# A change to a kernel

A Trainium2 kernel in Tile. Each change is traced through the code before it is run; then its result is given, and at the end why.

## The inputs

From the reference program:

~~~python
D_MODEL = 1024
BATCH = 1
SEQ = 1024
DEPTH = 1
CHUNK = 64
N_MEM = 256
NORM_EPS = 1e-6
RW_HEAD = 64
RW_HEADS = D_MODEL // RW_HEAD
RW_WIDTH = RW_HEADS * RW_HEAD
RW_DECAY_RANK = 64
RW_ICLR_RANK = 64
RW_GATE_RANK = 160
RW_LN_EPS = 64e-5
RW_COLS = 3 * RW_WIDTH + RW_DECAY_RANK + RW_ICLR_RANK + RW_GATE_RANK
RW_SPLITS = (RW_WIDTH, 2 * RW_WIDTH, 3 * RW_WIDTH,
             3 * RW_WIDTH + RW_DECAY_RANK,
             3 * RW_WIDTH + RW_DECAY_RANK + RW_ICLR_RANK)
HG_KEY = 128
HG_HEADS = D_MODEL // HG_KEY
HG_VAL = D_MODEL // HG_HEADS
HG_WIDTH = HG_HEADS * HG_KEY
HG_VWIDTH = HG_HEADS * HG_VAL
HG_COLS = 2 * HG_WIDTH + 2 * HG_VWIDTH
HG_SPLITS = (HG_WIDTH, 2 * HG_WIDTH, 2 * HG_WIDTH + HG_VWIDTH)
GATE_COLS = 2 * D_MODEL
IN_COLS = RW_COLS + HG_COLS + GATE_COLS
XA_HEADS = 4
XA_HEAD = D_MODEL // XA_HEADS
D_FF = ((8 * D_MODEL + 3 * 256 - 1) // (3 * 256)) * 256
kernel_name = 'rwkv7_hgrn2_griffin_merge_block'
_drawn_inputs = setup_inputs
def setup_inputs(seed: int = 0) -> dict:
    key = jax.random.key(seed)
    ks = iter(jax.random.split(key, 32))
    L, D = DEPTH, D_MODEL
    def nrm(shape, scale):
        return scale * jax.random.normal(next(ks), shape, jnp.float32)
    def gain(shape):
        return 1.0 + nrm(shape, 0.02)
    return {
        'x': nrm((BATCH, SEQ, D), 1.0),
        'mem': nrm((BATCH, N_MEM, D), 1.0),
        'norm_mix_g': gain((L, D)),
        'w_in': nrm((L, D, IN_COLS), D ** -0.5),
        'rw_mu': jax.random.uniform(next(ks), (L, RW_COLS), jnp.float32),
        'rw_w0': -1.0 + nrm((L, RW_WIDTH), 0.5),
        'rw_w2': nrm((L, RW_DECAY_RANK, RW_WIDTH), 0.5 * RW_DECAY_RANK ** -0.5),
        'rw_a0': nrm((L, RW_WIDTH), 0.1),
        'rw_a2': nrm((L, RW_ICLR_RANK, RW_WIDTH), 0.5 * RW_ICLR_RANK ** -0.5),
        'rw_g2': nrm((L, RW_GATE_RANK, RW_WIDTH), RW_GATE_RANK ** -0.5),
        'rw_k_k': 0.85 + nrm((L, RW_WIDTH), 0.02),
        'rw_k_a': gain((L, RW_WIDTH)),
        'rw_r_k': nrm((L, RW_HEADS, RW_HEAD), 0.1),
        'rw_ln_w': gain((L, RW_WIDTH)),
        'rw_ln_b': nrm((L, RW_WIDTH), 0.02),
        'hg_lb_logits': nrm((L + 1, HG_WIDTH), 0.5),
        'hg_norm_g': gain((L, HG_VAL)),
        'w_out': nrm((L, D, D), D ** -0.5),
        'norm_xa_g': gain((L, D)),
        'norm_mem_g': gain((L, D)),
        'xa_wq': nrm((L, D, D), D ** -0.5),
        'xa_wk': nrm((L, D, D), D ** -0.5),
        'xa_wv': nrm((L, D, D), D ** -0.5),
        'xa_wo': nrm((L, D, D), D ** -0.5),
        'norm_ffn_g': gain((L, D)),
        'ffn_w1': nrm((L, D, D_FF), D ** -0.5),
        'ffn_w3': nrm((L, D, D_FF), D ** -0.5),
        'ffn_w2': nrm((L, D_FF, D), D_FF ** -0.5),
        'norm_final_g': gain((D,)),
    }
def setup_inputs(seed=0):
    import zlib
    import numpy as np
    out = dict(_drawn_inputs(seed))
    spreads = {}
    factors = {'norm_mix_g': 3.561,
     'rw_w2': 2.93,
     'rw_a0': 3.72,
     'rw_k_k': 64.0,
     'rw_k_a': 8.0,
     'rw_ln_w': 64.0,
     'rw_ln_b': 64.0,
     'hg_lb_logits': 2.853,
     'hg_norm_g': 21.666,
     'norm_xa_g': 8.0,
     'norm_mem_g': 8.0,
     'norm_ffn_g': 22.387,
     'norm_final_g': 7.475}
    for name, (base, spread) in spreads.items():
        noise = np.random.default_rng([zlib.crc32(name.encode()), seed]).standard_normal(out[name].shape)
        drawn = base * np.exp(spread * noise) if base else spread * noise
        out[name] = __import__('jax').numpy.asarray(drawn.astype(out[name].dtype))
    for name, factor in factors.items():
        out[name] = (out[name] * factor).astype(out[name].dtype)
    return out
~~~

## The kernel

This version passes the check below. Parts that the changes do not touch are left out, as marked.

~~~python
import math
from contextlib import ExitStack
from itertools import chain
import concourse.bass as bass
import concourse.tile as tile
from concourse import mybir
from concourse.masks import make_identity
from concourse._compat import with_exitstack
F32 = mybir.dt.float32
F32R = mybir.dt.float32r
AF = mybir.ActivationFunctionType
ALU = mybir.AluOpType
# ... lines 13 to 15 left out
P = 128
D = 1024
S = 1024
KT = D // P
# ... lines 20 to 27 left out
class Pace:
# ... lines 29 to 33 left out
        self.held = set()
# ... lines 35 to 39 left out
        pace = self
        class Ring:
            def tile(self, shape, dtype, **kw):
                t = pool.tile(shape, dtype, **kw)
                b = kw.get("bufs", bufs)
                ring = pace.rings.setdefault((name, kw.get("tag", kw["name"])), (b, []))[1]
                if len(ring) >= b:
                    pace.place[t.name] = pace.used.get(ring[-b], 0.0)
                ring.append(t.name)
                return t
# ... lines 50 to 57 left out
    def hold(self, t):
        self.held.add(t.name)
        return t
    def drop(self, *ts):
        for t in ts:
            self.held.remove(t.name)
# ... lines 64 to 69 left out
        return func is not None and not any(func in self.SETS[i] for i in self.tables)
    def queues(self, nc):
        pace = self
# ... lines 73 to 157 left out
def tile_trunk(ctx, tc, x, mem, norm_mix_g, w_in, rw_mu, rw_w0, rw_w2, rw_a0, rw_a2, rw_g2,
# ... lines 159 to 184 left out
        at = 0
# ... lines 186 to 214 left out
    nc.gpsimd.memset(keep, 1.0)
    for b in (0, 64):
        for e, op in ((0, ALU.is_gt), (1, ALU.is_ge)):
            nc.gpsimd.affine_select(out=keep[b:b + 64, e, :], in_=keep[b:b + 64, e, :], compare_op=op,
                                    fill=0.0, base=0, pattern=[[1, 64]], channel_multiplier=-1)
    hsum = const.tile([P, P], F32, name="hsum")
    nc.gpsimd.memset(hsum, 0.0)
    nc.gpsimd.memset(hsum[0:64, 0:64], 1.0)
    nc.gpsimd.memset(hsum[64:128, 64:128], 1.0)
    def vc(name, i=0):
        if name == "mix":
            return GM[:, i:i + 1]
        return VC[:, VI[name] + i:VI[name] + i + 1]
    def vd(base, i=0):
        return VD[:, base + i:base + i + 1]
    OM_MU, NKK, OM_KA, LB, OM_LB = 0, 27, 35, 43, 51
    def rstd(dst, ss, tmp, n, inv, eps):
        nc.vector.tensor_scalar(tmp, ss, inv, eps, op0=ALU.mult, op1=ALU.add)
        nc.gpsimd.tensor_tensor(dst, tmp, nhalf[:, 0:n], op=ALU.pow)
    def split(hi, lo, src, hi_eng="act", lo_eng="pool"):
        if hi_eng == "act":
            nc.scalar.activation(hi, src, AF.Copy)
        else:
            nc.vector.tensor_copy(hi, src)
        e = nc.gpsimd if lo_eng == "pool" else nc.vector
        e.tensor_tensor(lo, src, hi.bitcast(F32), op=ALU.subtract)
    def load_split(pool, src, k0, n, hi, lo, step, bufs, alt=False, tag="wraw", **eng):
        s3 = src.rearrange("(k p) c -> p k c", p=P)
        kt = s3.shape[1]
        for k in range(0, kt, step):
            raw = pool.tile([P, step, n], F32, tag=tag, name="wraw", bufs=bufs)
            nc.sync.dma_start(out=raw, in_=s3[:, k:k + step, :])
            if alt:
                eng = dict(lo_eng=("pool", "dve")[k // step % 2])
            split(hi[:, k0 + k:k0 + k + step, :], lo[:, k0 + k:k0 + k + step, :], raw, **eng)
    def mm3(ps, ah, al, bh, bl, first, last):
        nc.tensor.matmul(ps, ah, bh, start=first, stop=False)
        nc.tensor.matmul(ps, ah, bl, start=False, stop=False)
        nc.tensor.matmul(ps, al, bh, start=False, stop=last)
    def normalize(src, pool, junk=None):
        n = len(src)
        ss = pool.tile([P, 3, 8], F32, tag="ss", name="ss", bufs=2)
        if junk is None:
            junk = pool.tile([P, D], mybir.dt.bfloat16, tag="junk", name="junk", bufs=1)
        for i in range(n):
            nc.scalar.activation(junk, src[i], AF.Square, accum_out=ss[:, 0, i:i + 1])
        rstd(ss[:, 2, 0:n], ss[:, 0, 0:n], ss[:, 1, 0:n], n, 1.0 / D, EPS)
        for i in range(n):
            nc.vector.tensor_scalar(src[i], src[i], ss[:, 2, i:i + 1], None, op0=ALU.mult)
    def transpose_split(src, g, hi, lo, tsl, psp, tag="tr", k0=0, kn=KT):
        n = len(src)
        for k in range(k0, k0 + kn):
            pt = psp.tile([P, HALF], F32, tag=tag, name="pt")
            for i in range(n):
                nc.tensor.transpose(pt[:, i * P:(i + 1) * P], src[i][:, k * P:(k + 1) * P], ident)
            h, l, pt = hi[:, k - k0, tsl], lo[:, k - k0, tsl], pt[:, 0:n * P]
            if g is None:
                nc.scalar.activation(h, pt, AF.Copy)
                nc.vector.tensor_tensor(l, pt, h.bitcast(F32), op=ALU.subtract)
            else:
                nc.scalar.activation(h, pt, AF.Copy, scale=vc(g, k))
                nc.vector.scalar_tensor_tensor(l, pt, vc(g, k), h.bitcast(F32), op0=ALU.mult, op1=ALU.subtract)
    def load_tokens(pool, src, t0, n):
        ts4 = []
        for i in range(t0, t0 + n):
            t = pool.tile([P, D], F32, tag="h", name="tok")
            nc.sync.dma_start(out=t, in_=src[i * P:(i + 1) * P, :])
            ts4.append(t)
        return ts4
    def scratch(name, shape):
        return dram.tile(shape, F32, name=name)
    yd = scratch("y_d", [KT, NHALF, P, HALF])
    ard = scratch("ar_d", [8, NHALF, P, 8, P])
    bkd = scratch("bk_d", [8, NHALF, P, 8, P])
    vd_ = scratch("v_d", [S, D])
    zd = scratch("z_d", [2, S // P, P, HALF])
    gd = scratch("g_d", [KT, NHALF, P, HALF])
    yad = scratch("ya_d", [2, 2, 2, 4, 32, S])
    sad = scratch("sa_d", [KT, NHALF, P, HALF])
    sbd = scratch("sb_d", [KT, NHALF, P, HALF])
# ... lines 295 to 301 stand in the diff
    upool = mix.enter_context(tpool(name="upool", bufs=1))
    uh = upool.tile([P, KT, S], F32R, name="uh")
    ul = upool.tile([P, KT, S], F32R, name="ul")
    eLall = upool.tile([P, 8, NHALF, 8], F32, name="eLall")
    wpool = mix.enter_context(tpool(name="w_in", bufs=2))
    def load_w(col, n=P, ring=None):
        hi = wpool.tile([P, KT, P], F32R, tag="whi", name="whi")
        lo = wpool.tile([P, KT, P], F32R, tag="wlo", name="wlo")
        pool, how = (ring, dict(bufs=4, tag="v", lo_eng="dve")) if ring else (wpool, dict(bufs=2, alt=True))
        load_split(pool, w_in[0, :, col:col + n], 0, n, hi[:, :, 0:n], lo[:, :, 0:n], 4, **how)
        return hi, lo
    U8 = mybir.dt.uint8
    C = 64
    rst = const.tile([P, HALF], mybir.dt.bfloat16, name="rst128")
    gnc = const.tile([P, 1], F32, name="gnc")
    mk = {h: const.tile([P, C], U8, name=f"mk{h}") for h in (0, 4, 8)}
    def hgrn_constants(pool):
        nc.gpsimd.memset(rst, 1.0)
        nc.gpsimd.memset(rst.rearrange("p (c t) -> p c t", t=C)[:, :, 0:1], 0.0)
        nc.sync.dma_start(out=gnc, in_=hg_norm_g[0].unsqueeze(1))
        nc.gpsimd.tensor_scalar(gnc, gnc, 0.125, None, op0=ALU.mult)
        same = {}
        for m in (1, 8, 4):
            d = same[m] = pool.tile([P, C], F32, name=f"same{m}")
            nc.gpsimd.memset(d, 1.0)
            for b in (0, C):
                if m == 1:
                    nc.gpsimd.affine_select(out=d[b:b + C, :], in_=d[b:b + C, :], compare_op=ALU.is_ge, fill=0.0, base=0,
                                            pattern=[[1, C]], channel_multiplier=-1)
                else:
                    d3 = d[b:b + C, :].rearrange("p (b t) -> p b t", t=m)
                    nc.gpsimd.affine_select(out=d3, in_=d3, compare_op=ALU.is_ge, fill=0.0, base=0,
                                            pattern=[[-m, C // m], [0, m]], channel_multiplier=1)
                    nc.gpsimd.affine_select(out=d3, in_=d3, compare_op=ALU.is_ge, fill=0.0, base=m - 1,
                                            pattern=[[m, C // m], [0, m]], channel_multiplier=-1)
            yield
        diff = pool.tile([P, C], F32, name="diff")
        nc.vector.tensor_tensor(mk[0], same[4], same[1], op=ALU.mult)
        nc.vector.tensor_tensor(diff, same[8], same[4], op=ALU.subtract)
        nc.vector.tensor_tensor(mk[4], diff, same[1], op=ALU.mult)
        nc.vector.tensor_scalar(diff, same[8], -1.0, 1.0, op0=ALU.mult, op1=ALU.add)
        nc.vector.tensor_tensor(mk[8], diff, same[1], op=ALU.mult)
        for _ in unit_blocks():
            yield
    tri = const.tile([P, 16, 16], mybir.dt.bfloat16, name="tri")
    hm = const.tile([P, 2, 16], F32, name="hm")
    lo16 = const.tile([P, 16], U8, name="lo16")
    Yd = const.tile([P, 8, 32], F32, name="Yd")
    def unit_blocks():
        sel = nc.gpsimd.affine_select
        nc.gpsimd.memset(tri, 1.0)
        sel(out=tri, in_=tri, compare_op=ALU.is_gt, fill=0.0, base=0, pattern=[[-1, 16], [1, 16]], channel_multiplier=0)
        yield
        nc.gpsimd.memset(hm, 1.0)
        for b in range(0, P, 32):
            r = hm[b:b + 32]
            sel(out=r[:, 0, :], in_=r[:, 0, :], compare_op=ALU.is_ge, fill=0.0, base=15, pattern=[[0, 16]],
                channel_multiplier=-1)
            sel(out=r[:, 1, :], in_=r[:, 1, :], compare_op=ALU.is_ge, fill=0.0, base=-16, pattern=[[0, 16]],
                channel_multiplier=1)
        nc.gpsimd.tensor_copy(lo16, hm[:, 1, :])
        yield
        nc.gpsimd.memset(Yd, 0.0)
        for b in range(0, P, 32):
            r = Yd[b:b + 32]
            sel(out=r, in_=r, compare_op=ALU.not_equal, fill=1.0, base=0, pattern=[[0, 8], [1, 32]],
                channel_multiplier=-1)
        yield
    def project_fm(pool, w, h, n=P, tag="proj"):
        ps = pool.tile([P, HALF], F32, tag=tag, name="pproj")
        sl = slice(h * HALF, (h + 1) * HALF)
        for k in range(KT):
            mm3(ps[0:n, :], w[0][:, k, 0:n], w[1][:, k, 0:n], uh[:, k, sl], ul[:, k, sl], k == 0, k == KT - 1)
        return ps
    def project_tm(ps, w, i):
        ts_ = slice(i * P, (i + 1) * P)
        for k in range(KT):
            mm3(ps, uh[:, k, ts_], ul[:, k, ts_], w[0][:, k, :], w[1][:, k, :], k == 0, k == KT - 1)
    def rw_prep(rctx):
        cp = rctx.enter_context(tpool(name="rp_c", bufs=1))
# ... lines 382 to 414 left out
        ahead, tiles = [], {}
# ... lines 416 to 582 left out
        def gate_weights(c):
            cs = slice(c * HALF, (c + 1) * HALF)
            raw = fp.tile([P, HALF], F32, tag="k", name="g2r", bufs=4)
            nc.sync.dma_start(out=raw, in_=rw_g2[0, 0:128, cs])
            gh = fp.tile([P, HALF], F32R, tag="g2h", name="g2h", bufs=1)
            gl = fp.tile([P, HALF], F32R, tag="g2l", name="g2l", bufs=1)
            split(gh, gl, raw)
            raw = fp.tile([P, HALF], F32, tag="k", name="g2r", bufs=4)
            for a in range(3):
                nc.sync.dma_start(out=raw[32 * a:32 * a + 32, :], in_=rw_g2[0, 128:160, cs])
            g3 = fp.tile([P, HALF], F32R, tag="g2s", name="g2s", bufs=1)
            nc.scalar.activation(g3[0:96, :], raw[0:96, :], AF.Copy)
            nc.vector.tensor_tensor(g3[64:96, :], raw[64:96, :], g3[64:96, :].bitcast(F32), op=ALU.subtract)
# ... lines 596 to 629 left out
    def mixing(mctx):
        pace = Pace()
        gp = pace.pool(mctx, tpool, name="hg_f", bufs=1)
        jp = pace.pool(mctx, tpool, name="rc_j", bufs=2)
# ... lines 634 to 653 left out
        at = 0
# ... lines 655 to 696 left out
        def bkt(n, BK):
            yield on("DVE", BK)
            BKT = BKTs[n] = pace.hold(jp.tile([P, 8, P], F32, tag="BKT", name="BKT"))
# ... lines 700 to 708 left out
            pace.drop(BKT)
# ... lines 710 to 714 left out
        def job(n):
# ... lines 716 to 727 left out
            for b, c4 in enumerate((slice(0, 4), slice(4, 8))):
                yield pe(BK, AR, first=PERIOD * n, room=W2,
                         cond=lambda: n < 1 or ((n < 2 or (steps[n - 2] >= 6 and ("py", n - 2) in flags)) and ("Ad", n - 1) in flags))
                if b == 0:
                    SR = jp.tile([P, 8, 2, 64], F32, tag="SR", name="SR")
                    BS = jp.tile([P, 8, 64], F32, tag="BS", name="BS")
# ... lines 734 to 739 left out
                for psc in pscs:
                    pace.hold(psc)
                for hh in range(2):
# ... lines 743 to 747 left out
                    pace.drop(psc)
# ... lines 749 to 792 left out
            py = pace.hold(pw.tile([P, 8, 16], F32, tag="w", name="py1"))
# ... lines 794 to 801 left out
            pace.drop(py)
# ... lines 803 to 806 left out
            pu = pace.hold(pw.tile([P, 2, 8, 32], F32, tag="w", name="pu1"))
# ... lines 808 to 821 left out
            pace.drop(pu)
            yield pe(TT, BS, room=W1, prio=-1)
            py = pace.hold(pw.tile([P, 8, 32], F32, tag="w", name="py2"))
# ... lines 825 to 834 left out
            pace.drop(py)
            yield pe(Y, U, room=W1, prio=-1)
            pu = pace.hold(pw.tile([P, 8, 32], F32, tag="w", name="pu2"))
# ... lines 838 to 845 left out
            pace.drop(pu)
# ... lines 847 to 849 left out
            Z = states[n]
            for c in range(2):
                yield pe(Z, AR, SR, prio=-2, cond=lambda: n == 0 or steps[n - 1] >= 7)
                if c == 0:
                    po = po_.tile([P, 4, 2, 64], F32, tag="o", name="po")
                    if i == 0:
                        for hh in range(2):
                            nc.vector.memset(Z[H[hh], 0::2, hh, :], 0.0)
                last = i == 7 and c == 1
                eL = eLall[:, j0:j0 + 4, h, c0 + c:c0 + c + 1].to_broadcast([P, 4, 64])
                for jj in range(4):
                    for hh in range(2):
                        nc.tensor.matmul(pr[H[hh], jj, :], AR[:, 2 * jj + c, 3 * hh, :], Z[:, 2 * jj + c, hh, :],
# ... lines 863 to 865 left out
                for jj in range(4):
                    for hh in range(2):
                        nc.tensor.matmul(po[H[hh], jj, c, :], AR[:, 2 * jj + c, 1 + hh, :],
                                         Z[:, 2 * jj + c, hh, :], start=jj == 0, stop=False)
                steps[n] += 1
                if not last:
                    yield on("POOL", Z, prio=-2)
                    Se = fp.tile([P, 4, 64], F32, tag="Se", name="Se")
                    for hh in range(2):
                        either(0.5).tensor_tensor(Se[H[hh]], Z[H[hh], c::2, hh, :], eL[H[hh]], op=ALU.mult)
# ... lines 876 to 879 left out
                for hh in range(2):
                    nc.scalar.activation(Z[H[hh], c::2, hh, :], pa[H[hh]], AF.Copy)
                steps[n] += 1
                yield pe(Z, BKTs[n], prio=-2, cond=lambda: ("BKT", n) in flags and (c == 0 or last or n + 1 in states))
                if not last:
                    for jj in range(4):
                        for hh in range(2):
                            nc.tensor.matmul(pS[H[hh], jj, :], BKTs[n][:, 2 * jj + c, H[hh]], Z[:, 2 * jj + c, hh, :],
                                             start=True, stop=True)
                for jj in range(4):
                    for hh in range(2):
                        nc.tensor.matmul(po[H[hh], jj, c, :], SR[:, 2 * jj + c, hh, :], Z[:, 2 * jj + c, hh, :],
                                         start=False, stop=jj == 3)
                if not last:
                    nc.vector.tensor_tensor(pS, pS, eL, op=ALU.mult)
                    to = Z[:, 1::2, :, :] if c == 0 else states[n + 1][:, 0::2, :, :]
# ... lines 896 to 946 left out
        def values(n, i, j0):
            yield on("SP", room=((jp, "Z", 1),), cond=lambda: n < 2 or steps[n - 2] >= 6)
            Z = states[n] = jp.tile([P, 8, 2, 64], F32, tag="Z", name="Z")
            v5 = vd_[i * P:(i + 1) * P, j0 * P:(j0 + 4) * P].rearrange("(c p) (j q f) -> p j c q f", p=64, q=2, f=64)
            for hh in range(2):
                for c in range(2):
                    nc.sync.dma_start(out=Z[H[1 - hh], c::2, hh, :], in_=v5[:, :, c, hh, :])
# ... lines 954 to 968 left out
        def spill(j, h, what, t):
            if j == NU - 1:
                kept[what, h] = t
            else:
                nc.sync.dma_start(out=(sad if what == "s" else sbd)[j, h], in_=t)
                pace.drop(t)
            ready(j, h, what)
        kept, pending, merged = {}, [], []
        def last_merge(j, h):
# ... lines 978 to 980 left out
            pace.drop(yb)
            yield on("POOL", y)
            nc.gpsimd.dma_start(out=yd[j, h], in_=y)
            pace.drop(y)
        late = lambda: steps[NJ - 1] >= 7 and at >= SLOTS * 2 * NW - 0
        def merges(e, q, pool, tags, bufs, name, when):
# ... lines 987 to 989 left out
            while True:
# ... lines 991 to 997 left out
                t = lambda n, shape, name: pace.hold(pool.tile(shape, F32, tag=tags[n], name=name, bufs=bufs))
# ... lines 999 to 1007 left out
                pace.drop(ya)
# ... lines 1009 to 1014 left out
                pace.drop(yb)
                yield on(e, y)
                q.dma_start(out=yd[j, h], in_=y)
                pace.drop(y)
                locks.discard(name)
        always = lambda: True
        T = lambda name: pace.hold(gp.tile([P, HALF], F32, tag="t", name=name, bufs=2))
        TD = lambda name: pace.hold(gp.tile([P, HALF], F32, tag="td", name=name, bufs=3))
        M_ = lambda name: pace.hold(gp.tile([P, HALF], F32, tag="m", name=name, bufs=4))
# ... lines 1024 to 1029 left out
        def ev_k(j, h, ps):
# ... lines 1031 to 1033 left out
            pace.drop(ps)
# ... lines 1035 to 1038 left out
        def ev_q(j, h, ps):
# ... lines 1040 to 1045 left out
            pace.drop(t, ps)
            flags.add(("q", j, h))
        def ev_s(j, h, ps):
# ... lines 1049 to 1052 left out
            s = X[j]["sb", h] = pace.hold(B2("sb"))
            nc.vector.scalar_tensor_tensor(s, t, 1.0, ps, op0=ALU.add, op1=ALU.mult)
            pace.drop(t, ps)
        def ev_g(j, h, ps):
# ... lines 1057 to 1059 left out
            pace.drop(ps)
            yield on("DVE", t, s)
            nc.vector.scalar_tensor_tensor(s, t, 1.0, s, op0=ALU.add, op1=ALU.mult)
            pace.drop(t)
            flags.add(("sb", j, h))
        def ev(name):
            def f(j, h, ps):
# ... lines 1067 to 1069 left out
                pace.drop(ps)
# ... lines 1071 to 1083 left out
        def ivt(j):
            yield pe(cond=lambda: ("it", j, 0) in flags and hstate.get("done", 0) >= NHALF * j)
            iv = X[j]["iv"] = gp.tile([P, 8, P], F32, tag="iv", name="iv")
            for h in range(NHALF):
# ... lines 1088 to 1090 left out
                pt = pace.hold(pw.tile([P, 4, P], F32, tag="w", name="piv"))
                for i in range(4):
                    nc.tensor.transpose(pt[:, i, :], it[:, i * P:(i + 1) * P], ident)
                pace.drop(it)
                yield on("ACT", pt, prio=-1)
                act(iv[:, 4 * h:4 * h + 4, :], pt, AF.Copy)
                pace.drop(pt)
                flags.add(("iv", j, h))
        def ev_sa(j, h, ps):
            if j == NU - 1:
# ... lines 1101 to 1103 left out
                pace.drop(ps)
# ... lines 1105 to 1113 left out
            pace.drop(ps)
            yield on("DVE", t, g)
            nc.vector.scalar_tensor_tensor(t, t, 1.0, g, op0=ALU.add, op1=ALU.mult)
            pace.drop(g)
            yield on("SP", t)
            spill(j, h, "s", t)
        def last_gates():
            j = NU - 1
            yield on("SP", yad, room=((fp, "BK", 1), (jp, "BS", 2)),
                     cond=lambda: steps[NJ - 1] >= 6 and all("a" in parts.get((j, h), ()) for h in range(NHALF)))
            g = kept["g"] = fp.tile([P, NHALF, HALF], F32, tag="BK", name="gya")
            ya = [jp.tile([P, HALF], F32, tag="BS", name="mya") for _ in range(NHALF)]
# ... lines 1126 to 1133 left out
        def memory():
            yield on("SP", room=((jp, "SR", 2), (jp, "BKT", 2)), cond=lambda: steps[NJ - 1] >= 6)
            for tag in ("SR", "BKT"):
                mT.extend(jp.tile([P, 4, NM], F32R, tag=tag, name="mT") for _ in range(2))
# ... lines 1138 to 1140 left out
        def ev_key(j, _, ps):
            tags = (("Se", "R"), ("TD", "UD"))[j % 2]
            yield on("DVE", ps, room=[(fp, t, 1) for t in tags], prio=-1)
            hi, lo = (fp.tile([P, NM], F32R, tag=t, name=f"key{n}") for n, t in enumerate(tags))
            nc.vector.tensor_copy(hi, ps[:, 0:NM])
            nc.vector.tensor_tensor(lo, ps[:, 0:NM], hi.bitcast(F32), op=ALU.subtract)
            pace.drop(ps)
# ... lines 1148 to 1166 left out
        def blocks(j, h, M):
# ... lines 1168 to 1177 left out
            pace.drop(d)
# ... lines 1179 to 1188 left out
        def state(j, h, M):
# ... lines 1190 to 1201 left out
            pace.drop(eb)
# ... lines 1203 to 1207 left out
            pkh = pace.hold(pw.tile([P, 4, P], F32, tag="w", name="pkh"))
            for q in range(4):
                nc.tensor.transpose(pkh[:, q, :], kh[:, ts[q]], ident)
            pace.drop(kh)
# ... lines 1212 to 1214 left out
            pace.drop(pkh)
# ... lines 1216 to 1218 left out
            pS = [pace.hold(pw.tile([P, 4, P], F32, tag="w", name=f"pSh{e}")) for e in range(2)]
# ... lines 1220 to 1231 left out
            pace.drop(*pS)
            hstate["S"] = S0[-1]
            M["S"] = S0
        def hgrn(j, h):
# ... lines 1236 to 1243 left out
            def scores(name, x, y):
                ps = pace.hold(pw.tile([P, 4, C], F32, tag="w", name=name))
# ... lines 1246 to 1248 left out
            def keep_scores(m, ps):
                nc.vector.copy_predicated(sc, mk[m].unsqueeze(1).to_broadcast([P, 4, C]), ps)
                pace.drop(ps)
# ... lines 1252 to 1255 left out
            pace.drop(qb, kb)
            for hh in (32, 4):
                start(level(j, h, hh, M))
            yield on("DVE", psB, prio=-1)
            keep_scores(0, psB)
            yield pe(cond=lambda: ("m", j, h, 8) in flags)
            yield pe(M[8], room=W1)
            psA = scores("psA", M[8], M[8])
            pace.drop(M[8])
            for hh in (16, 32):
                yield pe(cond=lambda: ("m", j, h, hh) in flags)
                yield pe(M[hh])
                for q in range(4):
                    for o in range(0, P, 2 * hh):
                        a, t = q * P + o, o % C
                        nc.tensor.matmul(psA[o:o + hh, q, t + hh:t + 2 * hh], M[hh][:, a:a + hh],
                                         M[hh][:, a + hh:a + 2 * hh], start=True, stop=True)
                pace.drop(M[hh])
            yield on("DVE", psA, prio=-1)
            keep_scores(8, psA)
            yield pe(cond=lambda: ("m", j, h, 4) in flags)
            yield pe(M[4], room=W1)
            flags.add(("free", j, h))
            hstate["begun"] = NHALF * j + h + 1
            psl = scores("psl", M[4], M[4])
            pace.drop(M[4])
            yield on("DVE", psl, prio=-1)
            keep_scores(4, psl)
            yield pe(cond=lambda: "S" in M and (j + h == 0 or ("yn", j, h) in flags))
            S0, qe, iv = M["S"], M["qe"], X[j]["iv"]
            yield pe(sc, qe, iv, *[s for s in S0[0:NC] if s is not None])
            po = ph.tile([P, 4, P], F32, tag="o", name="poh")
            for q, e in pairs:
                nc.tensor.matmul(po[E2[e], q, :], sc[E2[e], q, :], iv[E2[e], 4 * h + q, :], start=q == 0,
                                 stop=False)
            for c, (q, e) in enumerate(pairs):
                if S0[c] is not None:
                    nc.tensor.matmul(po[E2[e], q, :], qe[:, cs[c]], S0[c], start=False, stop=q == 3)
            hstate["done"] = NHALF * j + h + 1
            st = gp.tile([P, 3, 4], F32, tag="sth", name="sth", bufs=2)
            yield on("ACT", po)
            for q in range(4):
                junk = gp.tile([P, P], mybir.dt.bfloat16, tag="junkh", name="junkh")
                act(junk, po[:, q, :], AF.Square, accum_out=st[:, 0, q:q + 1])
            yield on("DVE", st)
            nc.vector.tensor_scalar(st[:, 1, :], st[:, 0, :], 0.25 / P, EPS, op0=ALU.mult, op1=ALU.add)
            yield on("POOL", st)
            nc.gpsimd.tensor_tensor(st[:, 2, :], st[:, 1, :], nhalf[:, 0:4], op=ALU.pow)
            yield on("DVE", st)
            y = gp.tile([P, 4, P], F32, tag="yn", name="yn")
            nc.vector.tensor_tensor(y, po, st[:, 2, :].unsqueeze(2).to_broadcast([P, 4, P]), op=ALU.mult)
            yield pe(cond=lambda: ("sb", j, h) in flags)
            yield pe(y, room=W1)
            pt = pace.hold(pw.tile([P, 4, P], F32, tag="w", name="pyb"))
            for q in range(4):
                nc.tensor.transpose(pt[:, q, :], y[:, q, :], ident)
            flags.add(("yn", j + h, 1 - h))
            sb = X[j]["sb", h]
            yield on("DVE", pt, sb, prio=-1)
            nc.vector.scalar_tensor_tensor(sb, pt.rearrange("p c t -> p (c t)"), gnc, sb, op0=ALU.mult, op1=ALU.mult)
            pace.drop(pt)
            yield on("SP", sb)
            spill(j, h, "b", sb)
            flags.add(("out", j, h))
        units, sets, slots, begin = [], [], [], []
        for j in range(NU):
            for col, f in ((D, ev_k), (0, ev_q), (2 * D, ev("it")), (3 * D, ev_s), (HGC + D, ev_g), (HGC, ev_sa)):
                sets.append((w_in, RWC + col + j * P))
                units += [(len(sets) - 1, j, h, f) for h in range(NHALF)]
        NW = len(sets)
        for j in range(KEYS):
            sets.append((xa_wk, j * P))
            units.append((len(sets) - 1, j, None, ev_key))
        for u, (c, j, h, f) in enumerate(units):
            if c == len(begin):
                begin.append(len(slots))
            step = KT // SLOTS if h is not None else 2
            slots += [(u, k, k + step) for k in range(0, KT, step)]
        total = len(slots)
        W = {}
        def weights(c):
            src, col = sets[c]
            s3 = src[0, :, col:col + P].rearrange("(k p) c -> p k c", p=P)
# ... lines 1339 to 1345 stand in the diff
                yield on("SP", prio=-2, room=((wp, "wraw", 2),), cond=lock("raw"))
                locks.add("raw")
                raws = []
                for k in (0, 4):
                    raws.append(wp.tile([P, 4, P], F32, tag="wraw", name="wraw", bufs=2))
                    nc.sync.dma_start(out=raws[-1], in_=s3[:, k:k + 4, :])
            own = NW <= c < NW + 2
            room = ((cp, f"AR{c % 2}", 1),) if own else ((wp, "whi", 1), (wp, "wlo", 1))
            free = 0 if own or c < 1 else begin[c - 1] if c < NW else begin[c - 3]
            for k in (0, 4):
                yield on("ACT", raws[k // 4], prio=0 if key else -2, room=room if k == 0 else (), first=free)
                if k == 0 and own:
                    t = cp.tile([P, 2, KT, P], F32R, tag=f"AR{c % 2}", name="wkey")
                    hi, lo = t[:, 0], t[:, 1]
                elif k == 0:
                    hi = wp.tile([P, KT, P], F32R, tag="whi", name="whi")
                    lo = wp.tile([P, KT, P], F32R, tag="wlo", name="wlo")
                act(hi[:, k:k + 4, :], raws[k // 4], AF.Copy)
                yield on("POOL", hi, prio=0 if key else -2)
# ... lines 1365 to 1371 stand in the diff
            nonlocal at, running
            if at == total:
                return False
            u, k0, k1 = slots[at]
            c, j, h, f = units[u]
            if c not in W:
                return False
            w = W[c]
            if k0 == 0:
                room = pace.space(pp, "proj", 1)
                if room is None or max(pace.ready(t) for t in w) > now or room > now or \
                        h is None and ("mem" not in flags or max(pace.ready(t) for t in mT) > now):
                    return False
                if at == begin[c] and c + 2 < NW:
                    start(weights(c + 2))
                running = pace.hold(pp.tile([P, HALF], F32, tag="proj", name="pproj"))
            for k in range(k0, k1):
                if h is None:
                    ps, b = running[:, 0:NM], [t[:, k % 4, :] for t in mT[k // 4::2]]
                else:
                    ps, b = running, [t[:, k, h * HALF:(h + 1) * HALF] for t in (uh, ul)]
                for n, (x, y) in enumerate(((0, 0), (1, 0), (0, 1))):
                    nc.tensor.matmul(ps, w[x][:, k, :], b[y], start=k + n == 0, stop=k + n == KT + 1)
            at += 1
            if k1 == KT:
                start(f(j, h, running))
            return True
        LEAD = 0.4
        RUN = 3
        with tc.manual_schedule(engines=ORDERED):
            for c in (0, 1, *range(NW, len(sets))):
                start(weights(c))
            for n in range(NJ):
                start(job(n))
            start(memory())
            fpm = fp, ("msb", "msa", "msb"), 1, "merge"
            start(merges("SP", nc.sync, *fpm, always))
            start(merges("POOL", nc.gpsimd, *fpm, late))
            start(merges("POOL", nc.gpsimd, gp, ("m", "m", "m"), 4, "late", late))
            start(last_gates())
            for j in range(NU):
                start(logs(j))
                start(ivt(j))
                for h in range(NHALF):
                    start(hgrn(j, h))
            stuck = since = 0
            while procs or at < total:
                now = pace.free["PE"]
                moved = False
                idle = set()
                while True:
                    e = min((e for e in ("SP", "ACT", "DVE", "POOL") if e not in idle and pace.free[e] <= now + LEAD),
                            key=pace.free.get, default=None)
                    if e is None:
                        break
                    c = [(d + 2 * p[1][6] + (1.3 if e == "ACT" and pace.switches(p[1][5]) else 0.0), p[2], p)
                         for p in procs if p[1][0] == e for d in (due(p),) if d is not None and d <= now + 0.1]
                    if c:
                        resume(min(c)[2])
                        moved, idle = True, set()
                    else:
                        idle.add(e)
                c = [(d + 2 * p[1][6], p[2], p) for p in procs if p[1][0] == "PE" for d in (due(p),)
                     if d is not None and d <= now]
                if c and (since == 0 or since >= RUN):
                    resume(min(c)[2])
                    since, moved = 0, True
                elif project():
                    since, moved = since + 1, True
                elif c:
                    resume(min(c)[2])
                    since, moved = 0, True
                if not moved:
                    pace.free["PE"] = now + 0.1
                    stuck += 1
                    assert stuck < 500
                else:
                    stuck = 0
    with ExitStack() as mctx:
        mixing(mctx)
# ... lines 1452 to 1463 left out
    def attention_block(xctx):
# ... lines 1465 to 1473 left out
        W = 256
        def load_raw(src, col):
            s3 = src[0, :, col:col + W].rearrange("(k p) c -> p k c", p=P)
            for k in range(0, KT, 2):
                raw = rp.tile([P, 2, W], F32, tag="wraw", name="wraw")
                nc.sync.dma_start(out=raw, in_=s3[:, k:k + 2, :])
                yield k, raw
        def load_w(src, col):
            w = []
            for k, raw in load_raw(src, col):
                hi, lo = (wp.tile([P, 2, W], F32R, tag=n, name=n) for n in ("whi", "wlo"))
                split(hi, lo, raw, lo_eng="dve")
# ... lines 1486 to 1491 left out
        def value_raw(c, k, queue=nc.sync):
            raw = rp.tile([P, HALF], F32, tag="wraw", name="wraw")
            queue.dma_start(out=raw, in_=xa_wv[0, k * P:(k + 1) * P, c * HALF:(c + 1) * HALF])
            return raw
        def values(c):
            cs = slice(c * HALF, (c + 1) * HALF)
            ps = [pp.tile([P, HALF], F32, tag="p", name="pvv") for _ in range(NMT)]
            for k in range(KT):
                raw = w0.pop(0) if w0 else value_raw(c, k)
                hi, lo = (wp.tile([P, HALF], F32R, tag=n, name=n) for n in ("whi", "wlo"))
                split(hi, lo, raw, lo_eng="dve")
# ... lines 1503 to 1513 left out
        for c in range(D // W):
            if 2 * c >= KEYS:
# ... lines 1516 to 1526 left out
        for n, t in enumerate((Kh, Kl)):
            nc.sync.dma_start(out=t[:, 0:KEYS, :].bitcast(F32), in_=kd[n])
# ... lines 1529 to 1554 left out
        def add_project(a, w, src, halves, ss=None, beside=iter(()), dst=None, between=lambda hs: None):
# ... lines 1556 to 1560 left out
            def load_next():
                c, k = todo[len(raws)]
                raws.append(rp.tile([P, HALF], F32, tag="wraw", name="wraw"))
# ... lines 1564 to 1616 left out
        for h, a in enumerate(yT):
            for k in range(KT):
                raw = hp.tile([P, HALF], F32, tag="h", name="yraw")
                nc.sync.dma_start(out=raw, in_=yd[k, h])
                split(a[0][:, k, :], a[1][:, k, :], raw, lo_eng="dve")
# ... lines 1622 to 1730 left out
    def raw(src, k, c, kn, cn, order=None):
        t = wp.tile([P, kn, cn], F32, tag="wraw", name="wraw", bufs=10)
# ... lines 1733 to 1817 left out
    def weights(f, early=False):
        if not early:
            return [[raw(w, k, (f + e) * P, HK, P) for e in (0, HF) for k in (0, HK)] for w in WS]
        A = [{}, {}]
        for b in (0, 2, 3, 1):
            for n, w in enumerate(WS):
                A[n][b] = raw(w, b % 2 * HK, (f + b // 2 * HF) * P, HK, P, order=loads[min(f, 1)])
# ... lines 1825 to 1841 left out
    def products(f, A):
# ... lines 1843 to 1855 left out
        for a11, a12, a21, a22 in A:
            T1.append(wp.tile([P, HK, P], F32, tag="wraw", name="T1", bufs=10))
# ... lines 1858 to 1970 left out
    w2 = lambda r, c: lambda f: raw(ffn_w2, f + r * HF, c * HALF, 1, HALF)
    def wsum(n):
        def load(f):
            t = wp.tile([P, 1, HALF], F32, tag="wraw", name="wraw", bufs=10)
# ... lines 1975 to 2045 left out
~~~

## The check

Each version is built for the chip and then run in the instruction-level simulator with its race detector on. The run must end, and the outputs must be finite and agree with the reference within bounds. A version can fail by a data race, a semaphore race, a deadlock, NaN or inf, wrong values, a read of memory that it has not written, or a refusal by the build. The simulator fills memory that was never written with NaN and refuses most reads of bytes that still belong to an earlier tile. Tile gives a tile its slot at its first write; tiles of one tag take their slots in the order in which the code first writes them, while other ready work may be reordered; a deadlock over slots is found when the kernel is built.

## Change 1, to the kernel above

~~~diff
--- before.py
+++ after.py
@@ -295,7 +295,7 @@
     NM = mem.shape[1]
     NMT = NM // P
     md = scratch("m_d", [2, 2, P, 4 * NM])
-    KEYS = 2
+    KEYS = 4
     kd = scratch("k_d", [2, P, KEYS, NM])
     tok3 = lambda ap, h, c0, n: ap[h * HALF:(h + 1) * HALF, c0:c0 + n].rearrange("(i p) f -> p i f", p=P)
     mix = ctx.enter_context(ExitStack())
@@ -1339,7 +1339,7 @@
             key = c >= NW
             if key:
                 yield on("SP", room=((jp, "Z", 1),), cond=lambda: steps[NJ - 1] >= 6)
-                raw = jp.tile([P, KT, P], F32, tag="Z", name="wraw")
+                raw = pace.hold(jp.tile([P, KT, P], F32, tag="Z", name="wraw"))
                 nc.sync.dma_start(out=raw, in_=s3)
                 raws = [raw[:, 0:4, :], raw[:, 4:8, :]]
             else:
@@ -1365,7 +1365,9 @@
                 e = either() if key else nc.gpsimd
                 e.tensor_tensor(lo[:, k:k + 4, :], raws[k // 4], hi[:, k:k + 4, :].bitcast(F32), op=ALU.subtract)
             W[c] = hi, lo
-            if not key:
+            if key:
+                pace.drop(raw)
+            else:
                 locks.remove("raw")
         running = None
         def project():
~~~

### Trace

1. Hunks in order.
 - `KEYS = 4` widens the DRAM tile `kd` to `[2, P, 4, NM]`. It also lengthens `sets`, `units`, `slots` and the start list, and moves the branch `2 * c >= KEYS` and the slice `Kh[:, 0:KEYS, :]`.
 - The key weight `raw` in `jp`, tag "Z", becomes held.
 - After `W[c] = hi, lo`, keys drop `raw`; the other sets still remove the "raw" lock.

2. Counts. Six sets per `j` give NW = 6·NU. NU is not printed, but D_MODEL = 1024 with HG_KEY = 128 suggests 8, so NW = 48. Keys become c = 48, 49, 50, 51 with columns 0, 128, 256, 384 of `xa_wk`. Each key unit has `step = 2`, so k0 = 0, 2, 4, 6: four slots, the last with `k1 == KT`. `begin` gains one entry per set, so `begin[51]` exists. `late` counts only `SLOTS * 2 * NW` slots and is unaffected.

3. The "Z" ring, with `jp` at bufs=2. Sets 48 and 49 take the slots of the last two states, as before. Set 50 wants the slot of raw 48. Could it take that slot before raw 48 is split? All four generators wait on the same condition, `steps[NJ - 1] >= 6`, with `room=((jp, "Z", 1),)`. Raw 48 is now held until both halves have passed `act` and the subtract. Lines 64 to 69 are left out, so how `space` treats a held name is unseen; the comparison `room is None` for `proj` shows a refusal value. Set 51 likewise follows raw 49.

4. Can the hold cycle? Set 48 needs AR0 and `first=0`, and set 49 needs AR1. Neither needs anything from sets 50 or 51. Once 48 is split, `pace.drop(raw)` opens 50; 49 opens 51. Sets 50 and 51 hold "Z" while waiting for `whi`/`wlo`, but no later user of "Z" is printed. Sets up to 47 never use "Z", so no circle forms.

5. Hold and drop pairing: could two held tiles named "wraw" collide in the `held` set, making the second `remove` fail? Pace keys `place`, `used` and `ring` by `t.name`, with one entry per tile. `mixing` already holds two "t" and four "m" tiles by the same route, and BKT for successive jobs under one given name. That use requires distinct `t.name` values. Each key generator assigns its own local `raw`, and `drop` runs once, after k = 4.

6. `whi`/`wlo` for sets 50 and 51, newly reached by `begin[c - 3]`. For an ordinary set, `begin[c - 1]` is the moment set c-2 is finished, which fits two slots. After set 47 the ring holds 46 and 47, because 48 and 49 use AR tiles. Set 50 takes the slot of 46, finished at `begin[47]` = `begin[50-3]`. Set 51 takes the slot of 47, finished at `begin[48]` = `begin[51-3]`. Both values are exact. If 51 allocated first, `at` would already be past `begin[48]`, so either order is safe. The ordinary sets precede them: `start(weights(c + 2))` launches 47 at `begin[45]`, and its allocation is allowed from `begin[46]`, before `begin[47]`. Set 47 also has priority -2 against 0.

7. `mT` is read by `t[:, k % 4, :] for t in mT[k // 4::2]`: k = 0 uses mT[0] and mT[2], k = 7 uses mT[1] and mT[3]. These tiles stay in SR and BKT with no later printed allocator, so two more units may read them.

8. `ev_key`: j = 2 takes ("Se", "R") again and j = 3 takes ("TD", "UD"). Is key 0 stored by then? `hi` and `lo` are not held in the printed part. Between evictions 0 and 2 lie two whole units of 24 matmuls each at 256 columns, and `room` asks for both tags. The store is in lines left out. Its POOL process has that whole span to be issued, and the tile release orders the DMA read against the new write. A size check closes too: NM = 256 floats matches the `[P, 4, 64]` of Se.

9. PSUM: each unit allocates `proj` only after `pace.space(pp, "proj", 1)`, and `ev_key` drops it. Two more units follow the same protocol.

10. Attention side. With `W = 256`, c = 0 and 1 cover key tiles 0 to 3 and are now skipped; c = 2 and 3 are computed. `kd` supplies `Kh[:, 0:4, :]` and `Kl[:, 0:4, :]`. Nothing is missed or written twice in the printed indices. Lines 1516 to 1526 are left out. `kd` is a tracked DRAM tile, so the read follows the stores. The Trainium skill page on DMA states that issue order alone would not suffice, but the read waits on completion through the tile dependency.

11. Weighing: no printed line breaks. The riskiest new access is raw 50 overwriting raw 48 in "Z", closed by `pace.hold(...)` with `pace.drop(raw)` after both splits. The second is `whi` of 50 and 51, closed by `begin[c - 3]`. What remains is the reuse of Se and R in `ev_key` and the unseen lines. The forecast is a pass.

Verdict before the run: it passes the check (chance of passing: 82 in 100).

### Result

The version passed the check. It also gave the right result on a Trainium2 chip.

## Why change 1 passed

A near version deadlocked:

~~~text
DeadlockException: Deadlock detected!
Tile wraw_15110 (needed by I-15111, InstDMACopy from kernel.py::78) is waiting for a slot of tag 'Z' of pool 'rc_j' (bufs=2); all of that tag's slots are held by wraw_15038, wraw_15077.
If the tiles on a line above must be live at the same time, raise bufs= for their tag or give some of them another tag.
  line 2042, in kernel: with _tile.TileContext(nc) as tc:
~~~

From that version to this one:

~~~diff
--- before.py
+++ after.py
@@ -1340,5 +1340,5 @@
             if key:
                 yield on("SP", room=((jp, "Z", 1),), cond=lambda: steps[NJ - 1] >= 6)
-                raw = jp.tile([P, KT, P], F32, tag="Z", name="wraw")
+                raw = pace.hold(jp.tile([P, KT, P], F32, tag="Z", name="wraw"))
                 nc.sync.dma_start(out=raw, in_=s3)
                 raws = [raw[:, 0:4, :], raw[:, 4:8, :]]
@@ -1366,5 +1366,7 @@
                 e.tensor_tensor(lo[:, k:k + 4, :], raws[k // 4], hi[:, k:k + 4, :].bitcast(F32), op=ALU.subtract)
             W[c] = hi, lo
-            if not key:
+            if key:
+                pace.drop(raw)
+            else:
                 locks.remove("raw")
         running = None
~~~

The easiest place to break was the two-slot ring of tag "Z" in `jp`. With `KEYS = 4`, four key generators each take a "Z" tile under the same `room=((jp, "Z", 1),)` and the same `steps[NJ - 1] >= 6`. A third raw tile must not be written before the splits of an earlier one have been issued.

`pace.hold(jp.tile(...))` marks the tile busy until `pace.drop(raw)`, which stands after both `act` calls and both subtracts.

The near version had neither line. Its message shows `wraw_15110`, needed by a DMA, waiting for "Z" while `wraw_15038` and `wraw_15077` hold both slots. So `room` alone let a third load through too early. Likely that load stood in the fixed order ahead of work that the earlier tiles' remaining reads needed. The message does not name the rest of the cycle or which sets the tiles serve.

That deadlock was found by the build. The deciding rule, that a tile waits for a free slot of its tag, comes from the message. `space` is not printed, so that it consults `held` is inferred from the repair.

The trace in hindsight. The forecast was right. Steps 3 and 4 decided it: the hold spans both splits, and sets 48 and 49 need nothing from 50 or 51. Recounted: 4 slots per key unit, 8 · 3 = 24 matmuls, `begin[47]` and `begin[48]`, and tiles 0 to 3 for c = 0 and 1 all agree.

Step 3 rested on the unprinted `space`, step 2 on an inferred NU, step 8 on the left-out store, and step 10 on the left-out branch. The pass settles these for this build. The number suffixes in the message support step 5's distinct `t.name` values. Step 8 compared only Se with NM; the other three tags' sizes were not checked.

To carry over. When more generators load through a two-slot ring under a hand-made schedule, check that each tile is marked busy until its last read has been issued. Check also that those reads need nothing from a generator still waiting for the ring.
